# A change to a kernel

A Trainium2 kernel in Tile for eight cores. Each change is traced through the code before it is run; then its result is given, and at the end why.

## The inputs

From the reference program:

~~~python
D_MODEL = 2048
BATCH = 1
SEQ = 256
DEPTH = 2
N_EVEN = (DEPTH + 1) // 2
N_ODD = DEPTH // 2
A_KEY = 128
A_VAL = 128
A_HEADS = D_MODEL // A_VAL
A_KDIM = A_HEADS * A_KEY
A_WIDTH = A_HEADS * A_VAL
A_CHUNK = 64
A_F_MIN = 1e-6
B_HEAD_DIM = 64
B_WIDTH = D_MODEL
B_HEADS = B_WIDTH // B_HEAD_DIM
B_GROUPS = 4
B_STATE = 128
B_CONV = 4
B_CHUNK = 128
B_CONV_CH = B_WIDTH + 2 * B_GROUPS * B_STATE
EVEN_IN_SIZES = (A_KDIM, A_KDIM, A_WIDTH, A_WIDTH, B_WIDTH, B_CONV_CH, B_HEADS)
EVEN_IN = sum(EVEN_IN_SIZES)
EVEN_MIX = A_WIDTH + B_WIDTH
C_WIDTH = D_MODEL
C_KERNEL = 31
FFN_HIDDEN = -(-8 * D_MODEL // (3 * 256)) * 256
RMS_EPS = 1e-6
LN_EPS = 1e-5
kernel_name = 'hgrn2_mamba2_conformer_hybrid'
~~~

The reference program's inputs, by name, type and shape, before any split over the cores:

~~~text
x: bfloat16 [1, 256, 2048]
mix_pre_g: bfloat16 [2, 2048]
mix_post_g: bfloat16 [2, 2048]
ffn_pre_g: bfloat16 [2, 2048]
ffn_post_g: bfloat16 [2, 2048]
hgrn_lb_logits: bfloat16 [1, 2048]
even_w_in: bfloat16 [1, 2048, 13344]
hgrn_norm_g: bfloat16 [1, 2048]
ssd_conv_w: bfloat16 [1, 4, 3072]
ssd_conv_b: bfloat16 [1, 3072]
ssd_dt_bias: bfloat16 [1, 32]
ssd_a_log: bfloat16 [1, 32]
ssd_d: bfloat16 [1, 32]
ssd_norm_g: bfloat16 [1, 2048]
even_w_out: bfloat16 [1, 4096, 2048]
conf_w1: bfloat16 [1, 2048, 4096]
conf_b1: bfloat16 [1, 4096]
conf_dw_w: bfloat16 [1, 31, 2048]
conf_dw_b: bfloat16 [1, 2048]
conf_ln_g: bfloat16 [1, 2048]
conf_ln_b: bfloat16 [1, 2048]
conf_w2: bfloat16 [1, 2048, 2048]
conf_b2: bfloat16 [1, 2048]
ffn_w_gate: bfloat16 [2, 2048, 5632]
ffn_w_up: bfloat16 [2, 2048, 5632]
ffn_w_down: bfloat16 [2, 5632, 2048]
~~~

## The kernel

This version passes the check below. Parts that the changes do not touch are left out, as marked.

~~~python
import numpy as np
import ml_dtypes
import concourse.bass as bass
from concourse import mybir
BF = mybir.dt.bfloat16
F32 = mybir.dt.float32
I32 = mybir.dt.int32
I16 = mybir.dt.int16
ALU = mybir.AluOpType
ACT = mybir.ActivationFunctionType
GROUPS = [list(range(8))]
ALL8 = ("core_a", "core_b", "hbm")
LEVELS = (4, 8, 16, 32, 64, 128)
def input_shard_spec():
    return {
# ... lines 16 to 25 left out
        "ssd_dt_bias": (None, ALL8),
        "ssd_a_log": (None, ALL8),
        "ssd_d": (None, ALL8),
    }
def const_table():
    cols = {}
    parts = []
    at = 0
    def put(name, arr):
        nonlocal at
        cols[name] = (at, arr.shape[1])
        parts.append(arr.astype(np.float32).astype(ml_dtypes.bfloat16))
        at += arr.shape[1]
    i = np.arange(128)
    s, t = i[:, None], i[None, :]
    put("ident", (s == t))
    put("tri", (s <= t))
    put("sel", (s % 16 == i[None, :16]))
    put("m4", (s // 4 == t // 4) & (s <= t))
    for b in LEVELS[1:]:
        put("m%d" % b, (s // b == t // b) & (s % b < b // 2) & (t % b >= b // 2))
    return np.ascontiguousarray(np.concatenate(parts, axis=1)), cols
def kernel(tc, ins, outs):
    nc = tc.nc
    out = outs[0]
    ins = {n: v[tuple([slice(None)] * len(v.shape))] for n, v in ins.items()}
    pid = nc.partition_id()
    ctab, ccol = const_table()
    cdram = nc.inline_tensor(ctab, name="ctab")
    pair = np.zeros((8, 8), np.float32)
    for c in range(8):
        pair[c, (c // 2) * 2:(c // 2) * 2 + 2] = 1.0 / 512
    pdram = nc.inline_tensor(pair, name="pairtab")
    from contextlib import ExitStack
    es = ExitStack()
    with es:
        cp = es.enter_context(tc.sbuf_pool(name="const", bufs=1))
        wp = es.enter_context(tc.sbuf_pool(name="weights", bufs=13))
        ap_ = es.enter_context(tc.sbuf_pool(name="acts", bufs=1))
        st = es.enter_context(tc.sbuf_pool(name="small", bufs=2))
        pm = es.enter_context(tc.psum_pool(name="pmm", bufs=5))
        ps = es.enter_context(tc.psum_pool(name="psm", bufs=3))
        V, S, G, T, SY = nc.vector, nc.scalar, nc.gpsimd, nc.tensor, nc.sync
        def mmt(name="mm"):
            return pm.tile([128, 512], F32, name=name, tag="mm")
        def smt(name="sm"):
# ... lines 72 to 98 stand in the diff
            if dtype == F32:
                w = w.bitcast(F32)
            o, at = [], 0
            for n in sizes:
                o.append(w[:, at:at + n])
                at += n
            return o
        xt = wtile()[:].rearrange("p (a d) -> p a d", a=2)
        xv = ins["x"][0].rearrange("(a p) d -> p a d", p=128)
        for a in range(2):
            SY.dma_start(out=xt[:, a, :], in_=xv[:, a, :])
        cst = cp.tile([128, ctab.shape[1]], BF, name="cst")
        S.dma_start(out=cst[:], in_=cdram[:, :])
# ... lines 112 to 119 stand in the diff
            v = w[:].rearrange("p (k c) -> p k c", k=16)
            for k in range(0, 16, 8):
                SY.dma_start(out=v[:, k:k + 8, :width], in_=w_in[:, k:k + 8, bass.ds(base + pid * (step or width), width)])
            return v
        wf = load_in(2048, 256)
# ... lines 125 to 137 stand in the diff
        r_at = 0
        def prow(name, ap, n):
            nonlocal r_at
# ... lines 141 to 152 stand in the diff
        prow("b1g", ins["conf_b1"][0:1, bass.ds(2048 + pid * 256, 256)].rearrange("a (c p) -> (a c) p", p=128), 2)
        prow("lng", ins["conf_ln_g"].rearrange("a (c p) -> (a c) p", p=128), 2)
        prow("lnb", ins["conf_ln_b"].rearrange("a (c p) -> (a c) p", p=128), 2)
# ... lines 156 to 167 stand in the diff
        G.dma_start(out=psel[:], in_=pdram[bass.ds(pid, 1), :].broadcast_to([128, 8]))
        xo = wtile()[0:32, 0:2048]
        for a in range(2):
            G.dma_start(out=xo[16 * a:16 * a + 16, :], in_=ins["x"][0, bass.ds(pid * 16 + 128 * a, 16), :])
        wv = load_in(4096, 256)
        wz = load_in(8192, 256)
        wgt = load_in(6144, 256)
        wo_d = ins["even_w_out"][0]
        wo = []
        for j in range(2):
            w = wtile()[:].rearrange("p (k c) -> p k c", k=2)
            SY.dma_start(out=w, in_=wo_d[bass.ds(2048 * j + pid * 256, 256), :].rearrange("(k p) c -> p k c", p=128))
            wo.append(w)
        def load_ffn(l):
            g = ins["ffn_w_gate"][l].rearrange("(k p) c -> p k c", p=128)
            u = ins["ffn_w_up"][l].rearrange("(k p) c -> p k c", p=128)
            gu = []
            for j in range(2):
                pr = []
                for src in (g, u):
                    w = wtile()[:].rearrange("p (k c) -> p k c", k=16)
                    SY.dma_start(out=w, in_=src[:, :, j * 256:(j + 1) * 256])
                    pr.append(w)
                for c in range(2):
                    gu.append((pr[0][:, :, c * 128:(c + 1) * 128], pr[1][:, :, c * 128:(c + 1) * 128]))
            w = wtile()[:].rearrange("p (k c) -> p k c", k=16)
            SY.dma_start(out=w[:, :, 0:128], in_=g[:, :, 512:640])
            SY.dma_start(out=w[:, :, 128:256], in_=u[:, :, 512:640])
            gu.append((w[:, :, 0:128], w[:, :, 128:256]))
            w = wtile()[:].rearrange("p (k c) -> p k c", k=16)
            SY.dma_start(out=w[:, :, 0:64], in_=g[:, :, 640:704])
            SY.dma_start(out=w[:, :, 64:128], in_=u[:, :, 640:704])
            gu.append((w[:, :, 0:128], None))
            dn = []
            d = ins["ffn_w_down"][l]
            for j in range(2):
                w = wtile()[:].rearrange("p (k c) -> p k c", k=2)
                SY.dma_start(out=w, in_=d[j * 256:(j + 1) * 256, :].rearrange("(k p) c -> p k c", p=128))
                dn += [w[:, 0, :], w[:, 1, :]]
            w = wtile()[:].rearrange("p (k c) -> p k c", k=2)
            SY.dma_start(out=w[:, 0, :], in_=d[512:640, :])
            SY.dma_start(out=w[0:64, 1, :], in_=d[640:704, :])
            dn += [w[:, 0, :], w[0:64, 1, :]]
            return gu, dn
        idb = C("ident")
        selb = C("sel")
        trif = cp.tile([128, 128], F32, name="trif")
        V.tensor_copy(trif[:], C("tri"))
        onesM = cp.tile([128, 128], BF, name="onesM")
        V.memset(onesM[:], 1.0 / 2048)
        ones1 = cp.tile([128, 128], F32, name="ones1")
        V.memset(ones1[:], 1.0)
        onesb = cp.tile([1, 128], BF, name="onesb")
        V.memset(onesb[:], 1.0)
        u0T = wtile()[:].rearrange("p (k t) -> p k t", k=16)
        ss0 = st.tile([128, 2], F32, name="ss0")
# ... lines 224 to 250 stand in the diff
            T.transpose(tp[:, c, 0:5], stC[:, c * 128:(c + 1) * 128], idb[0:5, 0:5])
        V.tensor_copy(pC[:], tp[:, :, 0:5])
        def gvec(which, l):
# ... lines 254 to 278 stand in the diff
                T.matmul(pdt[:, a * 4:a * 4 + 4], lhsT=u0T[:, k, a * 128:(a + 1) * 128], rhs=wdt[:, k, :], start=(k == 0), stop=(k == 15))
        pq = mmt("pq")
# ... lines 281 to 297 stand in the diff
        dabs = st.tile([128, 8], F32, name="dabs")
# ... lines 299 to 310 stand in the diff
        T.matmul(pcs[:, 4:8], lhsT=trif[:], rhs=da[:, 1, :], start=False, stop=True)
        csT = cp.tile([128, 2, 4], F32, name="csT")
        V.tensor_copy(csT[:].rearrange("p a h -> p (a h)"), pcs[:, 0:8])
        L, Gm, XQ, XK = scratch(BF, [1536, 1536, 512, 512])
        L = L.rearrange("p (h c) -> p h c", h=4)
        Gm = Gm.rearrange("p (h c) -> p h c", h=4)
        for hd in range(4):
            pd = smt("pd")
            l0 = da[:, 0, hd:hd + 1].broadcast_to([128, 128])
            l1 = da[:, 1, hd:hd + 1].broadcast_to([128, 128])
            T.matmul(pd[:, 0:128], lhsT=l0, rhs=trif[:], start=True, stop=True)
            T.matmul(pd[:, 128:256], lhsT=l0, rhs=ones1[:, 0:128], start=True, stop=False)
            T.matmul(pd[:, 128:256], lhsT=l1, rhs=trif[:], start=False, stop=True)
            Dm = st.tile([128, 384], F32, name="Dm")
# ... lines 325 to 401 stand in the diff
            if b == 4:
# ... lines 403 to 408 stand in the diff
        T.matmul(pcb[:, 256:384], lhsT=BT[:, 128:256], rhs=CT[:, 128:256], start=True, stop=True)
        CB = ap_.tile([128, 384], BF, name="CB")
        V.tensor_tensor(CB[:, 0:128], pcb[:, 0:128], C("tri"), ALU.mult)
        V.tensor_copy(CB[:, 128:256], pcb[:, 128:256])
        V.tensor_tensor(CB[:, 256:384], pcb[:, 256:384], C("tri"), ALU.mult)
        V.tensor_tensor(Gm[:], L[:], CB[:].unsqueeze(1).broadcast_to([128, 4, 384]), ALU.mult)
        yz, osb, xx = scratch(F32, [512, 512, 1024])
        yz = yz.rearrange("p (a c) -> p a c", a=2)
        osb = osb.rearrange("p (a c) -> p a c", a=2)
        xx = xx.bitcast(BF)
        mixT = xx[:, 0:1024].rearrange("p (c t) -> p c t", c=4)
        xtok = xx[:, 1024:1536].rearrange("p (a c) -> p a c", a=2)
        xdt = xx[:, 1536:2048].rearrange("p (a c) -> p a c", a=2)
        for a in range(2):
            tpx = ps.tile([128, 2, 128], BF, name="tpx", tag="sm")
            for c in range(2):
                T.transpose(tpx[:, c, :], xbc[:, c, a * 128:(a + 1) * 128], idb[:])
# ... lines 426 to 431 stand in the diff
            for hd in range(4):
                o_ = py[:, hd * 64:(hd + 1) * 64]
                if a == 0:
                    T.matmul(o_, lhsT=Gm[:, hd, 0:128], rhs=xdt[:, 0, hd * 64:(hd + 1) * 64], start=True, stop=True)
                else:
                    T.matmul(o_, lhsT=Gm[:, hd, 128:256], rhs=xdt[:, 0, hd * 64:(hd + 1) * 64], start=True, stop=False)
                    T.matmul(o_, lhsT=Gm[:, hd, 256:384], rhs=xdt[:, 1, hd * 64:(hd + 1) * 64], start=False, stop=True)
            yd = st.tile([128, 256], F32, name="yd")
            V.tensor_tensor(yd[:].rearrange("p (h c) -> p h c", h=4), xtok[:, a, :].rearrange("p (h c) -> p h c", h=4),
                            dsk[:].unsqueeze(2).broadcast_to([128, 4, 64]), ALU.mult)
            V.tensor_tensor(yd[:], yd[:], py[:, 0:256], ALU.add)
            V.tensor_tensor(yz[:, a, :], yd[:], zs[:, a, :], ALU.mult)
            jk = st.tile([128, 256], F32, name="jk")
            S.activation(jk[:], yz[:, a, :], ACT.Square, accum_out=yss[:, a:a + 1])
        yall = cp.tile([128, 8, 2], F32, name="yall")
        def gather(dst, src, pattern="R p f -> S p R f"):
            with tc.collective(replica_groups=GROUPS, shared_outs=[dst], sems=1) as cc:
                (recv,) = cc.sems
                inc = cc.remote_dma_broadcast_einops(dst, src, remote_sem=recv, repeat=pattern)
                cc.wait_inc(recv, inc, acquire=[dst])
        gather(yall[:], yss[:])
        yms = st.tile([128, 2], F32, name="yms")
        ysel = st.tile([128, 8, 2], F32, name="ysel")
        V.tensor_tensor(ysel[:], yall[:], psel[:].unsqueeze(2).broadcast_to([128, 8, 2]), ALU.mult)
        V.tensor_reduce(yms[:], ysel[:].rearrange("p r a -> p a r"), mybir.AxisListType.X, ALU.add)
        yr = st.tile([128, 2], F32, name="yr")
        rsqrt(yr[:], yms[:], 2, 1e-6)
        def out_rows(lhs_of, rhs_list, nk, half, evac=("v", "s")):
            snd = ap_.tile([128, 2048], BF, name="snd", tag="snd", bufs=2)
            for n in range(4):
                po = mmt("po")
                for k in range(nk):
                    T.matmul(po[:], lhsT=lhs_of(k), rhs=rhs_list[k][:, n * 512:(n + 1) * 512], start=(k == 0), stop=(k == nk - 1))
                if n % 2:
                    V.tensor_copy(snd[:, n * 512:(n + 1) * 512], po[:])
                else:
                    S.copy(snd[:, n * 512:(n + 1) * 512], po[:])
            return snd
        def exchange(snd, half, l, which_post, which_pre, l_pre, bias=None, final=False):
            rx = ap_.tile([128, 2048], BF, name="rx", tag="rx", bufs=2)
            with tc.collective(replica_groups=GROUPS, shared_outs=[rx[:]], sems=1) as cc:
                (recv,) = cc.sems
                inc = cc.remote_dma_broadcast_einops(rx[:], snd[:], remote_sem=recv, rearrange="R (S p) f -> S (R p) f")
                cc.wait_inc(recv, inc, acquire=[rx[:]])
            mt = ps.tile([128, 16, 16], F32, name="mt", tag="sm")
            for k in range(16):
                T.matmul(mt[:, k, :], lhsT=rx[:, k * 128:(k + 1) * 128], rhs=selb[:], start=True, stop=True)
            m = mt[:]
            if bias is not None:
                mb = st.tile([128, 16, 16], F32, name="mb")
                V.tensor_tensor(mb[:], mt[:], bias.unsqueeze(2).broadcast_to([128, 16, 16]), ALU.add)
                m = mb[:]
            def meansq(src):
                sq = st.tile([128, 16, 16], BF, name="sq")
                S.activation(sq[:], src, ACT.Square)
                ssp = ps.tile([128, 16], F32, name="ssp", tag="sm")
                for k in range(16):
                    T.matmul(ssp[:], lhsT=onesM[:], rhs=sq[:, k, :], start=(k == 0), stop=(k == 15))
                return ssp
            def bc(r):
                return r[:].unsqueeze(1).broadcast_to([128, 16, 16])
            ssp = meansq(m)
            t1 = st.tile([128, 16, 16], F32, name="t1")
            V.tensor_tensor(t1[:], m, gvec(which_post, l).unsqueeze(2).broadcast_to([128, 16, 16]), ALU.mult)
            r = st.tile([128, 16], F32, name="rr")
            rsqrt(r[:], ssp[:], 16, 1e-6)
            V.tensor_tensor(t1[:], t1[:], bc(r), ALU.mult)
            hh = h[:, half, :, :]
            V.tensor_tensor(hh, hh, t1[:], ALU.add)
            u = st.tile([128, 16, 16], BF, name="u")
            if final:
                V.tensor_copy(u[:], hh)
            else:
                ssp = meansq(hh)
                hg = st.tile([128, 16, 16], F32, name="hg")
                V.tensor_tensor(hg[:], hh, gvec(which_pre, l_pre).unsqueeze(2).broadcast_to([128, 16, 16]), ALU.mult)
                r2 = st.tile([128, 16], F32, name="rr2")
                rsqrt(r2[:], ssp[:], 16, 1e-6)
                V.tensor_tensor(u[:], hg[:], bc(r2), ALU.mult)
# ... lines 511 to 516 stand in the diff
        for a in range(2):
            po = smt("poh")
            for hd in range(2):
                o_ = po[:, hd * 128:(hd + 1) * 128]
                if a == 0:
                    T.matmul(o_, lhsT=Sd[:, hd, 0, :], rhs=vtok[:, 0, hd * 128:(hd + 1) * 128], start=True, stop=True)
                else:
                    T.matmul(o_, lhsT=S01[:, hd, :], rhs=vtok[:, 0, hd * 128:(hd + 1) * 128], start=True, stop=False)
                    T.matmul(o_, lhsT=Sd[:, hd, 1, :], rhs=vtok[:, 1, hd * 128:(hd + 1) * 128], start=False, stop=True)
            for hd in range(2):
# ... lines 527 to 534 stand in the diff
                V.scalar_tensor_tensor(on[:, hd * 128:(hd + 1) * 128], osb[:, a, hd * 128:(hd + 1) * 128], onr[:, a * 2 + hd:a * 2 + hd + 1],
                                       gs[:, a, hd * 128:(hd + 1) * 128], ALU.mult, ALU.mult)
            V.tensor_scalar(on[:, 256:512], yz[:, a, :], yr[:, a:a + 1], None, ALU.mult)
            tpo = ps.tile([128, 4, 128], BF, name="tpo", tag="sm")
            for c in range(4):
                T.transpose(tpo[:, c, :], on[:, c * 128:(c + 1) * 128], idb[:])
            for c in range(4):
# ... lines 542 to 547 stand in the diff
                wg, wu = gu[j]
                pg_ = mmt("pgu")
                for i, w in enumerate((wg, wu)):
                    if w is None:
                        continue
# ... lines 553 to 567 stand in the diff
            w = wtile()[:].rearrange("p (k c) -> p k c", k=16)
            SY.dma_start(out=w, in_=w1d[:, :, bass.ds(2048 * j + pid * 256, 256)])
            w1.append(w)
# ... lines 571 to 578 stand in the diff
        lall = cp.tile([128, 2, 8, 2], F32, name="lall")
        for a in range(2):
            ut = uts[a]
            for c in range(2):
                pw = mmt("pw1")
                for j in range(2):
# ... lines 585 to 592 stand in the diff
                o_ = pcv[:, c * 128:(c + 1) * 128]
                T.matmul(o_, lhsT=onesb[:], rhs=dwb[:, c * 128:(c + 1) * 128], start=True, stop=False)
                for k in range(31):
                    T.matmul(o_, lhsT=cpad[:, c, a * 128 + k:a * 128 + k + 128], rhs=ddiag[:, k * 2 + c, :], start=False, stop=(k == 30))
            y = st.tile([128, 256], F32, name="yc")
            S.activation(y[:], pcv[:, 0:256], ACT.Identity, accum_out=lst[:, a, 0:1])
            jk = st.tile([128, 256], F32, name="jk")
            S.activation(jk[:], pcv[:, 0:256], ACT.Square, accum_out=lst[:, a, 1:2])
            gather(lall[:, a, :, :], lst[:, a, :])
            ls = st.tile([128, 2], F32, name="ls")
            V.tensor_reduce(ls[:], lall[:, a, :, :].rearrange("p r s -> p s r"), mybir.AxisListType.X, ALU.add)
            V.tensor_scalar(ls[:], ls[:], 1.0 / 2048, None, ALU.mult)
            var = st.tile([128, 1], F32, name="var")
            V.tensor_tensor(var[:], ls[:, 0:1], ls[:, 0:1], ALU.mult)
            V.tensor_tensor(var[:], ls[:, 1:2], var[:], ALU.subtract)
            V.tensor_scalar(var[:], var[:], 0.0, None, ALU.max)
            lr = st.tile([128, 1], F32, name="lr")
            rsqrt(lr[:], var[:], 1, 1e-5)
            yn = st.tile([128, 256], BF, name="yn")
            V.tensor_scalar(yn[:], y[:], ls[:, 0:1], lr[:], ALU.subtract, ALU.mult)
            tpc = ps.tile([128, 2, 128], BF, name="tpc", tag="sm")
# ... lines 614 to 620 stand in the diff
            snd = ffn(a, uts[a], gu1, dn1)
            hf = exchange(snd, a, 1, 3, None, None, final=True)
            fin = ap_.tile([128, 2048], BF, name="fin", tag="snd", bufs=2)
            hc = wtile()[:, 0:2048].rearrange("p (k r t) -> p k r t", k=16, r=8)
            V.tensor_copy(hc[:, 0:8].rearrange("p k r t -> p r k t"), hf[:, :, 0:8, :])
            G.tensor_copy(hc[:, 8:16].rearrange("p k r t -> p r k t"), hf[:, :, 8:16, :])
            hcf = hc[:].rearrange("p k r t -> p k (r t)")
            for q in range(2):
                tpf = pm.tile([128, 8, 128], BF, name="tpf", tag="mm")
                for k in range(8):
                    T.transpose(tpf[:, k, :], hcf[:, q * 8 + k, :], idb[:])
                if q:
                    V.tensor_copy(fin[:, q * 1024:(q + 1) * 1024], tpf[:].rearrange("p k t -> p (k t)"))
                else:
                    S.copy(fin[:, q * 1024:(q + 1) * 1024], tpf[:].rearrange("p k t -> p (k t)"))
            SY.dma_start(out=out[0, a * 128:(a + 1) * 128, :], in_=fin[:])
~~~

## The check

Each version is built for the chip and then run in the instruction-level simulator with its race detector on. The run must end, and the outputs must be finite and agree with the reference within bounds. A version can fail by a data race, a semaphore race, a deadlock, NaN or inf, wrong values, a read of memory that it has not written, or a refusal by the build. The simulator fills memory that was never written with NaN and refuses most reads of bytes that still belong to an earlier tile. Tile gives a tile its slot at its first write; tiles of one tag take their slots in the order in which the code first writes them, while other ready work may be reordered; a deadlock over slots is found when the kernel is built. The race detector takes semaphore waits and drains, with what follows from them, as order. Queue order serves between TensorE's matmuls and transposes, except in the row-tile case below; on another engine it does not order a compute instruction's write after an earlier compute instruction's read, whatever the distance. It also counts as data races, when nothing orders them, two engines on one PSUM bank and 32-partition quadrant, reads included; two matmuls from different row tiles of one tiling mode into one bank and quadrant; and two Pool instructions in which different Q7 cores both read or both write the same 16 partitions, the cores being counted from each operand's start partition. A wait on an engine's compute instruction covers its earlier compute instructions. Most reads of SBUF or PSUM bytes last written under another tensor's name are refused, padding included.

## Change 1, to the kernel above

~~~diff
--- before.py
+++ after.py
@@ -72,27 +72,15 @@
             return ps.tile([128, 512], F32, name=name, tag="sm")
         def wtile():
             return wp.tile([128, 4096], BF, name="w", tag="w")
-        def rsqrt(dst, ms, n, eps):
+        def rsqrt(dst, ms, n, eps, scale=1.0):
             x = st.tile([128, n], F32, name="rx_x", tag="rs_x%d" % n)
-            V.tensor_scalar(x[:], ms, eps, None, ALU.add)
-            yi = st.tile([128, n], I32, name="rx_i", tag="rs_i%d" % n)
-            V.tensor_scalar(yi[:], x[:].bitcast(I32), 1, None, ALU.logical_shift_right)
-            yj = st.tile([128, n], I32, name="rx_j", tag="rs_j%d" % n)
-            V.tensor_scalar(yj[:], yi[:], -1.0, 1597463007.0, ALU.mult, ALU.add)
-            y = yj[:].bitcast(F32)
-            xh = st.tile([128, n], F32, name="rx_h", tag="rs_h%d" % n)
-            V.tensor_scalar(xh[:], x[:], -0.5, None, ALU.mult)
-            for it in range(3):
-                a = st.tile([128, n], F32, name="rx_a", tag="rs_a%d" % n)
-                V.tensor_tensor(a[:], y, y, ALU.mult)
-                b = st.tile([128, n], F32, name="rx_b", tag="rs_b%d" % n)
-                V.tensor_tensor(b[:], a[:], xh[:], ALU.mult)
-                if it == 2:
-                    V.scalar_tensor_tensor(dst, b[:], 1.5, y, ALU.add, ALU.mult)
-                else:
-                    y2 = st.tile([128, n], F32, name="rx_y", tag="rs_y%d" % n)
-                    V.scalar_tensor_tensor(y2[:], b[:], 1.5, y, ALU.add, ALU.mult)
-                    y = y2[:]
+            S.activation(x[:], ms, ACT.Ln, bias=eps_ap[eps], scale=scale)
+            S.activation(dst, x[:], ACT.Exp, scale=-0.5)
+        eps_ap = {}
+        for e_ in (1e-6, 1e-5):
+            t_ = cp.tile([128, 1], F32, name="eps%d" % len(eps_ap))
+            V.memset(t_[:], e_)
+            eps_ap[e_] = t_[:]
         S.preload_act_table_set("natural_log_exp_and_others")
         def scratch(dtype, sizes):
             w = wtile()[:]
@@ -112,8 +100,9 @@
         def C(name):
             a, n = ccol[name]
             return cst[:, a:a + n]
-        gpre0 = ap_.tile([128, 2048], BF, name="gpre0", tag="snd", bufs=2)
-        S.dma_start(out=gpre0[:], in_=ins["mix_pre_g"][0:1, :].broadcast_to([128, 2048]))
+        stA = cp.tile([128, 128], BF, name="stA")
+        for i, nm in enumerate(("mix_pre_g", "mix_post_g", "ffn_pre_g", "ffn_post_g")):
+            S.dma_start(out=stA[32 * i:32 * i + 32, :], in_=ins[nm].rearrange("l (k p) -> (l k) p", p=128))
         w_in = ins["even_w_in"][0].rearrange("(k p) c -> p k c", p=128)
         def load_in(base, width, step=None):
             w = wtile()
@@ -125,13 +114,22 @@
         wdt = cp.tile([128, 16, 4], BF, name="wdt")
         SY.dma_start(out=wdt[:], in_=w_in[:, :, bass.ds(13312 + pid * 4, 4)])
         wq = load_in(0, 256)
-        wxs = load_in(10240, 256)
         wbc = wtile()[:].rearrange("p (k c) -> p k c", k=16)
         for j in range(2):
             SY.dma_start(out=wbc[:, :, j * 128:(j + 1) * 128], in_=w_in[:, :, bass.ds(12288 + 512 * j + (pid // 2) * 128, 128)])
-        stA = cp.tile([128, 128], BF, name="stA")
-        for i, nm in enumerate(("mix_pre_g", "mix_post_g", "ffn_pre_g", "ffn_post_g")):
-            G.dma_start(out=stA[32 * i:32 * i + 32, :], in_=ins[nm].rearrange("l (k p) -> (l k) p", p=128))
+        wxs = load_in(10240, 256)
+        dtb = cp.tile([128, 4], BF, name="dtb")
+        G.dma_start(out=dtb[:], in_=ins["ssd_dt_bias"].broadcast_to([128, 4]))
+        alog = cp.tile([128, 4], BF, name="alog")
+        G.dma_start(out=alog[:], in_=ins["ssd_a_log"].broadcast_to([128, 4]))
+        dsk = cp.tile([128, 4], BF, name="dsk")
+        G.dma_start(out=dsk[:], in_=ins["ssd_d"].broadcast_to([128, 4]))
+        stC = cp.tile([5, 512], BF, name="stC")
+        for r_, n_, nm in ((0, 4, "ssd_conv_w"), (4, 1, "ssd_conv_b")):
+            src = ins[nm][0] if n_ == 4 else ins[nm]
+            G.dma_start(out=stC[r_:r_ + n_, 0:256], in_=src[:, bass.ds(pid * 256, 256)])
+            G.dma_start(out=stC[r_:r_ + n_, 256:384], in_=src[:, bass.ds(2048 + (pid // 2) * 128, 128)])
+            G.dma_start(out=stC[r_:r_ + n_, 384:512], in_=src[:, bass.ds(2560 + (pid // 2) * 128, 128)])
         stB = cp.tile([128, 128], BF, name="stB")
         V.memset(stB[:], 0.0)
         rows = {}
@@ -141,12 +139,6 @@
             rows[name] = r_at
             G.dma_start(out=stB[r_at:r_at + n, :], in_=ap)
             r_at += n
-        stC = cp.tile([5, 512], BF, name="stC")
-        for r_, n_, nm in ((0, 4, "ssd_conv_w"), (4, 1, "ssd_conv_b")):
-            src = ins[nm][0] if n_ == 4 else ins[nm]
-            G.dma_start(out=stC[r_:r_ + n_, 0:256], in_=src[:, bass.ds(pid * 256, 256)])
-            G.dma_start(out=stC[r_:r_ + n_, 256:384], in_=src[:, bass.ds(2048 + (pid // 2) * 128, 128)])
-            G.dma_start(out=stC[r_:r_ + n_, 384:512], in_=src[:, bass.ds(2560 + (pid // 2) * 128, 128)])
         prow("ag", ins["hgrn_norm_g"].rearrange("a (c p) -> (a c) p", p=128), 2)
         prow("bg", ins["ssd_norm_g"].rearrange("a (c p) -> (a c) p", p=128), 2)
         prow("b1a", ins["conf_b1"][0:1, bass.ds(pid * 256, 256)].rearrange("a (c p) -> (a c) p", p=128), 2)
@@ -156,12 +148,6 @@
         prow("b2", ins["conf_b2"].rearrange("a (c p) -> (a c) p", p=128), 16)
         prow("dw", ins["conf_dw_w"][0].rearrange("k (c p) -> (k c) p", p=128), 62)
         assert r_at <= 128, r_at
-        dtb = cp.tile([128, 4], BF, name="dtb")
-        G.dma_start(out=dtb[:], in_=ins["ssd_dt_bias"].broadcast_to([128, 4]))
-        alog = cp.tile([128, 4], BF, name="alog")
-        G.dma_start(out=alog[:], in_=ins["ssd_a_log"].broadcast_to([128, 4]))
-        dsk = cp.tile([128, 4], BF, name="dsk")
-        G.dma_start(out=dsk[:], in_=ins["ssd_d"].broadcast_to([128, 4]))
         dwb = cp.tile([1, 256], BF, name="dwb")
         G.dma_start(out=dwb[:], in_=ins["conf_dw_b"])
         psel = cp.tile([128, 8], F32, name="psel")
@@ -224,27 +210,32 @@
         junk = ap_.tile([128, 2048], BF, name="junk", tag="rx", bufs=2)
         S.activation(junk[:], xt[:, 0, :], ACT.Square, accum_out=ss0[:, 0:1])
         junk2 = ap_.tile([128, 2048], BF, name="junk2", tag="rx", bufs=2)
-        V.scalar_tensor_tensor(junk2[:], xt[:, 1, :], 1.0 / 2048, xt[:, 1, :], ALU.mult, ALU.mult, accum_out=ss0[:, 1:2])
-        V.tensor_scalar(ss0[:, 0:1], ss0[:, 0:1], 1.0 / 2048, None, ALU.mult)
-        r0 = st.tile([128, 2], F32, name="r0")
-        rsqrt(r0[:], ss0[:], 2, 1e-6)
-        for a in range(2):
-            xs_ = ap_.tile([128, 2048], BF, name="xscaled", tag="ut", bufs=2)
-            V.scalar_tensor_tensor(xs_[:], xt[:, a, :], r0[:, a:a + 1], gpre0[:], ALU.mult, ALU.mult)
-            for q in range(2):
-                tp = pm.tile([128, 8, 128], BF, name="tp", tag="mm")
-                for k in range(8):
-                    T.transpose(tp[:, k, :], xs_[:, (q * 8 + k) * 128:(q * 8 + k + 1) * 128], idb[:])
-                if q == 0:
-                    V.tensor_copy(u0T[:, q * 8:q * 8 + 8, a * 128:(a + 1) * 128], tp[:])
-                else:
-                    S.copy(u0T[:, q * 8:q * 8 + 8, a * 128:(a + 1) * 128], tp[:])
+        V.scalar_tensor_tensor(junk2[:], xt[:, 1, :], 1.0, xt[:, 1, :], ALU.mult, ALU.mult, accum_out=ss0[:, 1:2])
         pA = cp.tile([128, 128], F32, name="pA")
         pB = cp.tile([128, 128], F32, name="pB")
-        for src, dst in ((stA, pA), (stB, pB)):
+        def param_transpose(src, dst):
             tp = ps.tile([128, 128], BF, name="tpp", tag="sm")
             T.transpose(tp[:], src[:], idb[:])
             V.tensor_copy(dst[:], tp[:])
+        param_transpose(stA, pA)
+        r0 = st.tile([128, 2], F32, name="r0")
+        xsc = []
+        for a in range(2):
+            rsqrt(r0[:, a:a + 1], ss0[:, a:a + 1], 1, 1e-6, scale=1.0 / 2048)
+            xs_ = ap_.tile([128, 2048], BF, name="xscaled", tag="ut", bufs=2)
+            V.tensor_scalar(xs_[:], xt[:, a, :], r0[:, a:a + 1], None, ALU.mult)
+            xsc.append(xs_)
+        for q in range(4):
+            tp = pm.tile([128, 4, 256], BF, name="tp", tag="mm")
+            for a in range(2):
+                for k in range(4):
+                    T.transpose(tp[:, k, a * 128:(a + 1) * 128], xsc[a][:, (q * 4 + k) * 128:(q * 4 + k + 1) * 128], idb[:])
+            for k in range(4):
+                kt = q * 4 + k
+                if k % 2 == 0:
+                    V.tensor_scalar(u0T[:, kt, :], tp[:, k, :], pA[:, kt:kt + 1], None, ALU.mult)
+                else:
+                    S.activation(u0T[:, kt, :], tp[:, k, :], ACT.Copy, scale=pA[:, kt:kt + 1])
         pC = cp.tile([128, 4, 5], F32, name="pC")
         tp = ps.tile([128, 4, 6], BF, name="tpp", tag="sm")
         for c in range(4):
@@ -254,25 +245,20 @@
             return pA[:, which * 32 + l * 16:which * 32 + l * 16 + 16]
         def pcol(name, c=0):
             return pB[:, rows[name] + c:rows[name] + c + 1]
-        h = cp.tile([128, 2, 16, 16], F32, name="h")
-        tp = ps.tile([128, 16, 32], BF, name="tph", tag="sm")
-        for k in range(16):
-            T.transpose(tp[:, k, :], xo[:, k * 128:(k + 1) * 128], idb[0:32, 0:32])
-        for a in range(2):
-            V.tensor_copy(h[:, a, :, :], tp[:, :, a * 16:(a + 1) * 16])
         cdiag = cp.tile([128, 16, 128], BF, name="cdiag")
         for k in range(4):
             for c in range(4):
                 V.tensor_scalar(cdiag[:, c * 4 + k, :], idb[:], pC[:, c, k:k + 1], None, ALU.mult)
-        ddiag = cp.tile([128, 62, 128], BF, name="ddiag")
-        for i in range(62):
-            G.tensor_scalar(ddiag[:, i, :], idb[:], pB[:, rows["dw"] + i:rows["dw"] + i + 1], None, ALU.mult)
         def proj_cm(dst, w, c):
             for k in range(16):
                 T.matmul(dst, lhsT=w[:, k, c * 128:(c + 1) * 128], rhs=u0T[:, k, :], start=(k == 0), stop=(k == 15))
+        act_order = tc.manual_schedule(engines={mybir.EngineType.Activation})
+        act_order.__enter__()
         pf = mmt("pf")
-        for c in range(2):
-            proj_cm(pf[:, c * 256:(c + 1) * 256], wf, c)
+        pf2 = mmt("pf2")
+        for k in range(16):
+            for c, p_ in ((0, pf), (1, pf2)):
+                T.matmul(p_[:, 0:256], lhsT=wf[:, k, c * 128:(c + 1) * 128], rhs=u0T[:, k, :], start=(k == 0), stop=(k == 15))
         pdt = smt("pdt")
         for a in range(2):
             for k in range(16):
@@ -281,17 +267,15 @@
         for c in range(2):
             proj_cm(pq[:, c * 256:(c + 1) * 256], wq, c)
         fc, ef, nl, B = scratch(F32, [512] * 4)
-        V.tensor_scalar(fc[:], pf[:], -30.0, None, ALU.max)
-        S.activation(ef[:], fc[:], ACT.Exp, scale=-1.0)
-        S.activation(nl[:], ef[:], ACT.Ln, bias=1.0)
+        for c, p_ in ((0, pf), (1, pf2)):
+            V.tensor_scalar(fc[:, c * 256:(c + 1) * 256], p_[:, 0:256], -30.0, None, ALU.max)
+        S.activation(ef, fc, ACT.Exp, scale=-1.0)
+        S.activation(nl, ef, ACT.Ln, bias=1.0)
         FLOOR = 13.815510557964274
-        V.tensor_scalar(nl[:], nl[:], FLOOR, None, ALU.min)
-        V.tensor_tensor_scan(B[:], ones1[:, 0:1].broadcast_to([128, 512]), nl[:], 0.0, ALU.mult, ALU.add)
-        r1 = fc
-        V.tensor_scalar(r1[:], ef[:], 1.0, None, ALU.add)
-        V.reciprocal(r1[:], r1[:])
         kk = ap_.tile([128, 512], BF, name="kk")
-        V.tensor_tensor(kk[:], ef[:], r1[:], ALU.mult)
+        V.tensor_tensor(fc, fc, nl, ALU.add)
+        V.tensor_scalar(nl, nl, FLOOR, None, ALU.min)
+        V.tensor_tensor_scan(B, ones1[:, 0:1].broadcast_to([128, 512]), nl, 0.0, ALU.mult, ALU.add)
         dx = st.tile([128, 8], F32, name="dx")
         V.tensor_tensor(dx[:].rearrange("p (a h) -> p a h", a=2), pdt[:, 0:8].rearrange("p (a h) -> p a h", a=2),
                         dtb[:].unsqueeze(1).broadcast_to([128, 2, 4]), ALU.add)
@@ -299,12 +283,31 @@
         V.scalar_tensor_tensor(dabs[:], dx[:], -1.0, dx[:], ALU.mult, ALU.min)
         S.activation(dabs[:], dabs[:], ACT.Exp)
         S.activation(dabs[:], dabs[:], ACT.Ln, bias=1.0)
+        aexp = st.tile([128, 4], F32, name="aexp")
+        S.activation(aexp[:], alog[:], ACT.Exp)
+        S.activation(kk[:], fc, ACT.Exp, scale=-1.0)
         dt = cp.tile([128, 2, 4], F32, name="dt")
         V.scalar_tensor_tensor(dt[:].rearrange("p a h -> p (a h)"), dx[:], 0.0, dabs[:], ALU.max, ALU.add)
-        aexp = st.tile([128, 4], F32, name="aexp")
-        S.activation(aexp[:], alog[:], ACT.Exp)
         da = cp.tile([128, 2, 4], F32, name="da")
         V.tensor_tensor(da[:], dt[:], aexp[:].unsqueeze(1).broadcast_to([128, 2, 4]), ALU.mult)
+        E = {}
+        Es = scratch(BF, [512] * 8)
+        Dl = ap_.tile([128, 512], F32, name="Dl", tag="Dl", bufs=2)
+        Bv = B.rearrange("p (b m) -> p b m", m=4)
+        V.tensor_tensor(Dl[:].rearrange("p (b m) -> p b m", m=4), Bv, Bv[:, :, 1:2].broadcast_to([128, 128, 4]), ALU.subtract)
+        for nm, sc in (("q4", -1.0), ("k4", 1.0)):
+            E[nm] = Es.pop()
+            S.activation(E[nm], Dl[:], ACT.Exp, scale=sc)
+        for n_, b in enumerate(LEVELS[1:] + (256,)):
+            m = b // 2
+            Dl = ap_.tile([128, 512], F32, name="Dl", tag="Dl", bufs=2)
+            Bv = B.rearrange("p (b h m) -> p b h m", h=2, m=m)
+            Dv = Dl[:].rearrange("p (b h m) -> p b h m", h=2, m=m)
+            ref = Bv[:, :, 0, m - 1:m].broadcast_to([128, 512 // b, m])
+            G.tensor_tensor(Dv[:, :, 0, :], Bv[:, :, 0, :], ref, ALU.subtract)
+            V.tensor_tensor(Dv[:, :, 1, :], ref, Bv[:, :, 1, :], ALU.subtract)
+            E[b] = Es.pop()
+            S.activation(E[b], Dl[:], ACT.Exp)
         pcs = smt("pcs")
         T.matmul(pcs[:, 0:4], lhsT=trif[:], rhs=da[:, 0, :], start=True, stop=True)
         T.matmul(pcs[:, 4:8], lhsT=ones1[:, 0:128], rhs=da[:, 0, :], start=True, stop=False)
@@ -325,77 +328,31 @@
             V.tensor_scalar(Dm[:, 0:256], pd[:, 0:256], csT[:, 0, hd:hd + 1], 0.0, ALU.subtract, ALU.max)
             V.tensor_scalar(Dm[:, 256:384], pd[:, 128:256], csT[:, 1, hd:hd + 1], 0.0, ALU.subtract, ALU.max)
             S.activation(L[:, hd, :], Dm[:], ACT.Exp, scale=-1.0)
-        E = {}
-        Es = scratch(BF, [512] * 8)
-        Dl = ap_.tile([128, 512], F32, name="Dl", tag="Dl", bufs=2)
-        Bv = B[:].rearrange("p (b m) -> p b m", m=4)
-        V.tensor_tensor(Dl[:].rearrange("p (b m) -> p b m", m=4), Bv, Bv[:, :, 1:2].broadcast_to([128, 128, 4]), ALU.subtract)
-        for nm, sc in (("q4", -1.0), ("k4", 1.0)):
-            E[nm] = Es.pop()
-            S.activation(E[nm][:], Dl[:], ACT.Exp, scale=sc)
-        for b in LEVELS[1:] + (256,):
-            m = b // 2
-            Dl = ap_.tile([128, 512], F32, name="Dl", tag="Dl", bufs=2)
-            Bv = B[:].rearrange("p (b h m) -> p b h m", h=2, m=m)
-            Dv = Dl[:].rearrange("p (b h m) -> p b h m", h=2, m=m)
-            ref = Bv[:, :, 0, m - 1:m].broadcast_to([128, 512 // b, m])
-            V.tensor_tensor(Dv[:, :, 0, :], Bv[:, :, 0, :], ref, ALU.subtract)
-            V.tensor_tensor(Dv[:, :, 1, :], ref, Bv[:, :, 1, :], ALU.subtract)
-            E[b] = Es.pop()
-            S.activation(E[b][:], Dl[:], ACT.Exp)
         S.preload_act_table_set("silu_and_others")
         qs = ap_.tile([128, 512], BF, name="qs")
         S.activation(qs[:], pq[:], ACT.Silu)
-        xpad = ap_.tile([128, 4, 259], BF, name="xpad")
-        V.memset(xpad[:, :, 0:3], 0.0)
-        for w, base in ((wxs, 0), (wbc, 2)):
-            px = mmt("px")
-            for c in range(2):
-                proj_cm(px[:, c * 256:(c + 1) * 256], w, c)
-            V.tensor_copy(xpad[:, base:base + 2, 3:259], px[:].rearrange("p (c t) -> p c t", c=2))
-        xbc = ap_.tile([128, 4, 256], BF, name="xbc")
-        for c in range(4):
-            pc = smt("pc")
-            for k in range(4):
-                T.matmul(pc[:, 0:256], lhsT=cdiag[:, c * 4 + k, :], rhs=xpad[:, c, k:k + 256], start=(k == 0), stop=(k == 3))
-            S.activation(xbc[:, c, :], pc[:, 0:256], ACT.Silu, bias=pC[:, c, 4:5])
-        vtok = ap_.tile([128, 2, 256], BF, name="vtok")
-        zs = ap_.tile([128, 2, 256], BF, name="zs")
-        gs = ap_.tile([128, 2, 256], BF, name="gs")
-        for a in range(2):
-            pv = mmt("pv")
-            for i, w in enumerate((wv, wz)):
-                for k in range(16):
-                    T.matmul(pv[:, i * 256:(i + 1) * 256], lhsT=u0T[:, k, a * 128:(a + 1) * 128], rhs=w[:, k, :], start=(k == 0), stop=(k == 15))
-            V.tensor_copy(vtok[:, a, :], pv[:, 0:256])
-            S.activation(zs[:, a, :], pv[:, 256:512], ACT.Silu)
-        pg = mmt("pg")
-        for a in range(2):
-            for k in range(16):
-                T.matmul(pg[:, a * 256:(a + 1) * 256], lhsT=u0T[:, k, a * 128:(a + 1) * 128], rhs=wgt[:, k, :], start=(k == 0), stop=(k == 15))
-        S.activation(gs[:].rearrange("p a c -> p (a c)"), pg[:], ACT.Silu)
         Sd = ap_.tile([128, 2, 2, 128], BF, name="Sd")
         S01 = ap_.tile([128, 2, 128], BF, name="S01")
-        for b in LEVELS + (256,):
+        def score_level(b):
             if b == 4:
-                V.tensor_tensor(XQ[:], qs[:], E["q4"][:], ALU.mult)
-                V.tensor_tensor(XK[:], kk[:], E["k4"][:], ALU.mult)
-                XKb, XQb = XK, XQ
+                V.tensor_tensor(XQ, qs[:], E["q4"], ALU.mult)
+                V.tensor_tensor(XK, kk[:], E["k4"], ALU.mult)
+                xk, xq = XK, XQ
             else:
                 m = b // 2
                 X = ap_.tile([128, 512], BF, name="X", tag="X", bufs=2)
-                vw = lambda t_: t_[:].rearrange("p (b h m) -> p b h m", h=2, m=m)
-                V.tensor_tensor(vw(X)[:, :, 0, :], vw(kk)[:, :, 0, :], vw(E[b])[:, :, 0, :], ALU.mult)
-                V.tensor_tensor(vw(X)[:, :, 1, :], vw(qs)[:, :, 1, :], vw(E[b])[:, :, 1, :], ALU.mult)
-                XKb = XQb = X[:]
+                vw = lambda t_: t_.rearrange("p (b h m) -> p b h m", h=2, m=m)
+                V.tensor_tensor(vw(X[:])[:, :, 0, :], vw(kk[:])[:, :, 0, :], vw(E[b])[:, :, 0, :], ALU.mult)
+                V.tensor_tensor(vw(X[:])[:, :, 1, :], vw(qs[:])[:, :, 1, :], vw(E[b])[:, :, 1, :], ALU.mult)
+                xk = xq = X[:]
             psS = smt("psS")
             if b == 256:
                 for hd in range(2):
-                    T.matmul(psS[:, hd * 128:(hd + 1) * 128], lhsT=XKb[:, hd * 256:hd * 256 + 128], rhs=XQb[:, hd * 256 + 128:hd * 256 + 256], start=True, stop=True)
+                    T.matmul(psS[:, hd * 128:(hd + 1) * 128], lhsT=xk[:, hd * 256:hd * 256 + 128], rhs=xq[:, hd * 256 + 128:hd * 256 + 256], start=True, stop=True)
                 V.tensor_copy(S01[:].rearrange("p h t -> p (h t)"), psS[:, 0:256])
-                continue
+                return
             for j in range(4):
-                T.matmul(psS[:, j * 128:(j + 1) * 128], lhsT=XKb[:, j * 128:(j + 1) * 128], rhs=XQb[:, j * 128:(j + 1) * 128], start=True, stop=True)
+                T.matmul(psS[:, j * 128:(j + 1) * 128], lhsT=xk[:, j * 128:(j + 1) * 128], rhs=xq[:, j * 128:(j + 1) * 128], start=True, stop=True)
             msk = C("m%d" % b).unsqueeze(1).broadcast_to([128, 4, 128])
             Sdv = Sd[:].rearrange("p h a t -> p (h a) t")
             pv3 = psS[:].rearrange("p (j t) -> p j t", j=4)
@@ -403,6 +360,34 @@
                 V.tensor_tensor(Sdv, pv3, msk, ALU.mult)
             else:
                 V.copy_predicated(Sdv, msk.bitcast(I16), pv3)
+        xpad = ap_.tile([128, 4, 259], BF, name="xpad")
+        V.memset(xpad[:, :, 0:3], 0.0)
+        xbc = ap_.tile([128, 4, 256], BF, name="xbc")
+        def conv_pair(w, base):
+            px = mmt("px")
+            for c in range(2):
+                proj_cm(px[:, c * 256:(c + 1) * 256], w, c)
+            V.tensor_copy(xpad[:, base:base + 2, 3:259], px[:].rearrange("p (c t) -> p c t", c=2))
+            for c in range(base, base + 2):
+                pc = smt("pc")
+                for k in range(4):
+                    T.matmul(pc[:, 0:256], lhsT=cdiag[:, c * 4 + k, :], rhs=xpad[:, c, k:k + 256], start=(k == 0), stop=(k == 3))
+                S.activation(xbc[:, c, :], pc[:, 0:256], ACT.Silu, bias=pC[:, c, 4:5])
+        score_level(4)
+        score_level(8)
+        conv_pair(wbc, 2)
+        for b in LEVELS[2:] + (256,):
+            score_level(b)
+        conv_pair(wxs, 0)
+        vtok = ap_.tile([128, 2, 256], BF, name="vtok")
+        zs = ap_.tile([128, 2, 256], BF, name="zs")
+        gs = ap_.tile([128, 2, 256], BF, name="gs")
+        def proj_tm(w):
+            p_ = mmt("ptm")
+            for a in range(2):
+                for k in range(16):
+                    T.matmul(p_[:, a * 256:(a + 1) * 256], lhsT=u0T[:, k, a * 128:(a + 1) * 128], rhs=w[:, k, :], start=(k == 0), stop=(k == 15))
+            return p_
         BT, CT = xbc[:, 2, :], xbc[:, 3, :]
         pcb = smt("pcb")
         T.matmul(pcb[:, 0:256], lhsT=BT[:, 0:128], rhs=CT, start=True, stop=True)
@@ -426,6 +411,13 @@
             V.tensor_copy(xtok[:, a, :], tpx[:].rearrange("p c t -> p (c t)"))
             V.tensor_tensor(xdt[:, a, :].rearrange("p (h c) -> p h c", h=4), xtok[:, a, :].rearrange("p (h c) -> p h c", h=4),
                             dt[:, a, :].unsqueeze(2).broadcast_to([128, 4, 64]), ALU.mult)
+        pv = proj_tm(wv)
+        V.tensor_copy(vtok[:].rearrange("p a c -> p (a c)"), pv[:])
+        pz = proj_tm(wz)
+        S.activation(zs[:].rearrange("p a c -> p (a c)"), pz[:], ACT.Silu)
+        pg = proj_tm(wgt)
+        S.activation(gs[:].rearrange("p a c -> p (a c)"), pg[:], ACT.Silu)
+        act_order.__exit__(None, None, None)
         yss = cp.tile([128, 2], F32, name="yss")
         for a in range(2):
             py = smt("py")
@@ -511,6 +503,17 @@
             ut = ap_.tile([128, 8, 256], BF, name="ut", tag="ut", bufs=2)
             gather(ut[:], u[:].rearrange("p k t -> p (k t)"))
             return ut[:].rearrange("p r (k t) -> p r k t", k=16)
+        h = cp.tile([128, 2, 16, 16], F32, name="h")
+        tp = ps.tile([128, 16, 32], BF, name="tph", tag="sm")
+        for k in range(16):
+            T.transpose(tp[:, k, :], xo[:, k * 128:(k + 1) * 128], idb[0:32, 0:32])
+        for a in range(2):
+            V.tensor_copy(h[:, a, :, :], tp[:, :, a * 16:(a + 1) * 16])
+        param_transpose(stB, pB)
+        ddiag = cp.tile([128, 62, 128], BF, name="ddiag")
+        def build_ddiag(lo, hi):
+            for i in range(lo, hi):
+                V.tensor_scalar(ddiag[:, i, :], idb[:], pB[:, rows["dw"] + i:rows["dw"] + i + 1], None, ALU.mult)
         uts = [None, None]
         oss = cp.tile([128, 4], F32, name="oss")
         onr = st.tile([128, 4], F32, name="onr")
@@ -527,8 +530,7 @@
                 jk = st.tile([128, 128], F32, name="jk2")
                 S.activation(jk[:], po[:, hd * 128:(hd + 1) * 128], ACT.Square, accum_out=oss[:, a * 2 + hd:a * 2 + hd + 1])
             V.tensor_copy(osb[:, a, :], po[:, 0:256])
-        V.tensor_scalar(oss[:], oss[:], 1.0 / 128, None, ALU.mult)
-        rsqrt(onr[:], oss[:], 4, 1e-6)
+        rsqrt(onr[:], oss[:], 4, 1e-6, scale=1.0 / 128)
         for a in range(2):
             on = st.tile([128, 512], BF, name="on")
             for hd in range(2):
@@ -542,6 +544,10 @@
                 V.tensor_scalar(mixT[:, c, a * 128:(a + 1) * 128], tpo[:, c, :], pcol("ag" if c < 2 else "bg", c % 2), None, ALU.mult)
             snd = out_rows(lambda k: mixT[:, k, a * 128:(a + 1) * 128], [wo[0][:, 0, :], wo[0][:, 1, :], wo[1][:, 0, :], wo[1][:, 1, :]], 4, a)
             uts[a] = exchange(snd, a, 0, 1, 2, 0)
+        def sigmoid(t, x):
+            S.activation(t, x, ACT.Exp, scale=-1.0)
+            S.activation(t, t, ACT.Ln, bias=1.0)
+            S.activation(t, t, ACT.Exp, scale=-1.0)
         def ffn(half, ut, gu, dn):
             hT = ap_.tile([128, 6, 128], BF, name="hT", tag="hT", bufs=2)
             for j in range(6):
@@ -553,15 +559,19 @@
                     for k in range(16):
                         T.matmul(pg_[:, i * 128:(i + 1) * 128], lhsT=w[:, k, :], rhs=ut[:, :, k, :], start=(k == 0), stop=(k == 15))
                 n = 128 if j < 5 else 64
-                sg = st.tile([128, 128], BF, name="sg")
-                S.activation(sg[0:n, :], pg_[0:n, 0:128], ACT.Silu)
                 up = pg_[:, 128:256] if j < 5 else pg_[64:128, 0:128]
-                V.tensor_tensor(hT[0:n, j, :], sg[0:n, :], up, ALU.mult)
+                gc = st.tile([128, 128], F32, name="gc")
+                V.tensor_scalar(gc[0:n, :], pg_[0:n, 0:128], -40.0, None, ALU.max)
+                sg = st.tile([128, 128], F32, name="sg")
+                sigmoid(sg[0:n, :], gc[0:n, :])
+                V.tensor_tensor(gc[0:n, :], gc[0:n, :], up, ALU.mult)
+                V.tensor_tensor(hT[0:n, j, :], gc[0:n, :], sg[0:n, :], ALU.mult)
             return out_rows(lambda k: hT[:, k, :] if k < 5 else hT[0:64, 5, :], dn, 6, half)
         gu, dn = load_ffn(0)
         for a in range(2):
             snd = ffn(a, uts[a], gu, dn)
             uts[a] = exchange(snd, a, 0, 3, 0, 1)
+            build_ddiag(31 * a, 31 * a + 31)
         w1d = ins["conf_w1"][0].rearrange("(k p) c -> p k c", p=128)
         w1 = []
         for j in range(2):
@@ -571,8 +581,6 @@
         w2 = wtile()[:].rearrange("p (k c) -> p k c", k=2)
         SY.dma_start(out=w2, in_=ins["conf_w2"][0].rearrange("(k p) c -> p k c", p=128))
         gu1, dn1 = load_ffn(1)
-        b1gh = cp.tile([128, 2], F32, name="b1gh")
-        V.tensor_scalar(b1gh[:], pB[:, rows["b1g"]:rows["b1g"] + 2], 0.5, None, ALU.mult)
         cpad = ap_.tile([128, 2, 286], BF, name="cpad")
         V.memset(cpad[:, :, 0:30], 0.0)
         lst = cp.tile([128, 2, 2], F32, name="lst")
@@ -585,8 +593,8 @@
                     for k in range(16):
                         T.matmul(pw[:, j * 128:(j + 1) * 128], lhsT=w1[j][:, k, c * 128:(c + 1) * 128], rhs=ut[:, :, k, :], start=(k == 0), stop=(k == 15))
                 th = st.tile([128, 128], F32, name="th")
-                S.activation(th[:], pw[:, 128:256], ACT.Tanh, bias=b1gh[:, c:c + 1], scale=0.5)
-                V.tensor_scalar(th[:], th[:], 0.5, 0.5, ALU.mult, ALU.add)
+                V.tensor_scalar(th[:], pw[:, 128:256], pcol("b1g", c), -40.0, ALU.add, ALU.max)
+                sigmoid(th[:], th[:])
                 V.scalar_tensor_tensor(cpad[:, c, 30 + a * 128:30 + (a + 1) * 128], pw[:, 0:128], pcol("b1a", c), th[:], ALU.add, ALU.mult)
             pcv = smt("pcv")
             for c in range(2):
@@ -614,7 +622,12 @@
             cT = st.tile([128, 2, 128], BF, name="cT")
             for c in range(2):
                 T.transpose(tpc[:, c, :], yn[:, c * 128:(c + 1) * 128], idb[:])
-                S.activation(cT[:, c, :], tpc[:, c, :], ACT.Silu, bias=pcol("lnb", c), scale=pcol("lng", c))
+                lx = st.tile([128, 128], F32, name="lx")
+                V.tensor_scalar(lx[:], tpc[:, c, :], pcol("lng", c), pcol("lnb", c), ALU.mult, ALU.add)
+                lc = st.tile([128, 128], F32, name="lc")
+                V.tensor_scalar(lc[:], lx[:], -40.0, None, ALU.max)
+                sigmoid(lc[:], lc[:])
+                V.tensor_tensor(cT[:, c, :], lx[:], lc[:], ALU.mult)
             snd = out_rows(lambda k: cT[:, k, :], [w2[:, 0, :], w2[:, 1, :]], 2, a)
             uts[a] = exchange(snd, a, 1, 1, 2, 1, bias=pB[:, rows["b2"]:rows["b2"] + 16])
         for a in range(2):
~~~

### Trace

1. Hunks in order.
 - `rsqrt` becomes `Ln` then `Exp` on ScalarE; two `eps` tiles are added in `cp`.
 - `gpre0` is removed; `stA` loads move to the ScalarE queue; small loads are reordered and `wbc` goes before `wxs`.
 - Input norm: scale folded into `rsqrt`; transposes go into `[128, 4, 256]` BF tiles of tag `mm`; the pre gain moves to `pA` columns.
 - `pf` splits into `pf` and `pf2`; ScalarE gets a `manual_schedule` region; `kk` comes from an `Exp`.
 - `E` moves before `L`, half of `Dl` goes to GpSimd; score levels, convolutions and projections are reordered.
 - `h`, `pB`, `ddiag` move later; `ddiag` goes to VectorE.
 - `Silu`/`Tanh` in the FFN and conformer become `sigmoid`; new tiles `gc`, `lx`, `lc`; `b1gh` is removed.

2. `rsqrt`: exp(-0.5·ln(scale·ms + eps)) is the wanted value. The bias is a `[128,1]` F32 tile written by `V.memset(t_[:], e_)`, and ACTIVATE takes such a pointer. Keys used are 1e-6 and 1e-5, both present. Scales: 1/2048 for `ss0` (its old multiplies are gone, and `junk2` now uses 1.0), 1/128 for `oss`, 1.0 for `ssp` (already averaged by `onesM`), for `yms` (`psel` holds 1/512) and for `var`. All match. The two eps tiles carry names `eps0` and `eps1`; if the tag were the variable `t_`, one slot would serve both for ever. The explicit name is different per tile, in the same way as `name="jk2"` beside `name="jk"` under variable `jk`; they are read as separate tags.

3. Does any ACTIVATE meet a wrong table? After `silu_and_others` the code now runs `Ln`. The Trainium skill (ScalarE: Activation LUTs) says a back-end pass puts a load before each activation that needs one, so switches cost time only.

4. Input norm. `stA` row 32·0 + 0·16 + k is `mix_pre_g` layer 0, so `pA[:, kt]` is the gain for channel block kt. First trip q=0: kt 0..3; last q=3: kt 12..15. `param_transpose(stA, pA)` precedes. `tp` is 4·256·2 = 2048 bytes, one bank. Each transpose has 128 unit-step columns, even and 4-byte aligned. VectorE reads even k and ScalarE odd k of the same bank: would that collide? Tile serialises any same-bank pair of two engines within a tensor, so they are ordered. `xsc` keeps two tiles alive in tag `ut` with bufs=2: exactly enough.

5. `pf`/`pf2` interleave two accumulation groups over k, but in separate PSUM tiles, hence separate banks; `start` of one cannot clear the other. `fc` receives both halves, columns 0..255 and 256..511.

6. `kk`: `fc + nl` is f + ln(1+e^-f), and its negative exponential is e^-f/(1+e^-f), the old `ef * r1`. The add reads `nl` before the `FLOOR` minimum overwrites it, in code order with Tile tracking. `fc` is not overwritten before `kk` reads it. At the clamp f=-30 the cancellation error stays tiny.

7. `E`: `Es` has 8 pieces; pops are q4, k4 and 8, 16, 32, 64, 128, 256, eight in all. At b=8, m=4, 64 blocks; at b=256, m=128, 2 blocks. GpSimd writes half 0 and VectorE half 1 of `Dl`, all in SBUF, disjoint; ScalarE's read waits for both through Tile. All Pool operands start at partition 0, so each Q7 core stays in its own 16 partitions.

8. Tag `w`, 13 slots: xt, wf, wq, wbc, wxs, xo, wv, wz, wgt, wo0, wo1, u0T, fc-scratch are 1..13. `Es` is 14 and takes xt's slot after `xs_`; `L` is 15 after `pf`/`pf2`; `yz` is 16 after `pq`. ScalarE's fixed order writes `Es` before `L`, the same order as the allocation. `xo` now lives until `h`, but nothing before `h` needs its slot. `load_ffn(0)` asks for 9 tiles, 17..25; releases of wbc, wxs, wv, wz, wgt, u0T, `B`, `Es`, `L` and xo come from earlier work. No cycle.

9. Does the ScalarE region deadlock over PSUM? Its order is ef, nl, dabs, aexp, kk, E, L, qs, xbc 2–3, xbc 0–1, zs, gs. Tag `mm` (5): pf, pf2, pq, px, px, then ptm tiles; `pq` waits for qs, which depends only on earlier work. Tag `sm` (3): psS freed by VectorE, pc by the same ScalarE order. Each first write follows code order and each release depends on earlier entries. Closed by the matching order of `score_level` and `conv_pair` calls.

10. Moved reads. `pcb` reads xbc 2 and 3, `tpx` reads 0 and 1, both after their `conv_pair`. `copy_predicated` for b≥8 follows `score_level(4)`, which fills all of `Sd`. `h` and `pB` are filled before the first `exchange` call and before `pcol("ag")`. `build_ddiag` runs 0..30, then 31..61: all 62 before `pcv`. `dtb`, `alog`, `dsk`, `stC` are loaded earlier than before.

11. `sigmoid` is exp(-ln(1+e^-x)), clamped at -40: e^40 ≈ 2.4e17 is finite. FFN: gc·up·sg is silu·up; at j=5 the PSUM operand starts at 64 and the SBUF one at 0, only one SBUF input, rows 0..63. Conformer gate: b1g added once, no half, matching the dropped tanh form. `lx` is written for full rows before `lc`; its unclamped value multiplies the sigmoid. Two pointer scalars are both F32.

12. Space, per partition. `w`: 106496. `acts`: snd, rx, ut 24576; kk 1024, Dl 4096, qs 1024, xpad 2072, xbc 2048, vtok/zs/gs 3072, Sd 1024, S01 512, X 2048, CB 768, hT 3072, cpad 1144: 46480. `const`: ddiag 15872, cdiag 4096, cst 2080, h 2048, the rest 5208: 29304. `small`: 14252 each, 28504 doubled. Total 210784; rounding small tiles up to 32 bytes adds about 760, giving 211544. The limit is about 208 KiB, some 212,800 bytes, so about 1.3 KB is left. The old Newton tags gave space back; growth is under 2 KB. It fits, narrowly.

13. Weighing: no certain fault is found. The riskiest new access is the shared reading of `tp` by VectorE and ScalarE in one bank, closed by Tile's same-bank ordering; the residual risks are the thin space margin and the unseen behaviour of `manual_schedule`. The forecast is that the version passes.

Verdict before the run: it passes the check (chance of passing: 79 in 100).

### Result

The version passed the check.

## Why change 1 passed

A near version deadlocked:

~~~text
concourse.bass_interp.DeadlockException: Deadlock detected!
Tile eps_121 (needed by I-122, InstMemset from kernel.py::82) is waiting for a slot of tag 'eps' (without tag= or offset=, a tile's tag is its name) of pool 'const' (bufs=1); all of that tag's slots are held by eps_119.
If the tiles on a line above must be live at the same time, raise bufs= for their tag or give some of them another tag.
Core 0, ins I-2064, InstActivation from kernel.py::77 deadlocked waiting for instruction I-122, InstMemset from kernel.py::82 to complete in instruction I-2064
[cut]
~~~

From that version to this one:

~~~diff
--- before.py
+++ after.py
@@ -79,5 +79,5 @@
         eps_ap = {}
         for e_ in (1e-6, 1e-5):
-            t_ = cp.tile([128, 1], F32, name="eps")
+            t_ = cp.tile([128, 1], F32, name="eps%d" % len(eps_ap))
             V.memset(t_[:], e_)
             eps_ap[e_] = t_[:]
~~~

The easiest place to break was the new bias table. `eps_ap` builds two tiles in one loop from pool `const`, opened with `bufs=1`, and both must stay live: `rsqrt` reads `bias=eps_ap[eps]` for 1e-6 from the input norm to the last `exchange`, and for 1e-5 in the layer norm between them.

The line that keeps it right is `name="eps%d" % len(eps_ap)`: the dictionary grows between trips, so the names are `eps0` and `eps1`. The deciding rule comes from the message: without `tag=` or `offset=` a tile's tag is its name, and tiles of one tag share that tag's `bufs` slots.

With `name="eps"` both tiles had tag `eps` and one slot. `eps_119` held it, so I-122, the `V.memset` of `eps_121`, could not get a slot, and the activation I-2064 waited for I-122. I-2064 is likely the layer norm's `Ln` with 1e-5: later `Ln` calls in `exchange` still read the 1e-6 tile, so its slot could not be released first. The message does not name that pair.

The pass settles nothing about the chip.

The trace in hindsight. The forecast was right. Step 2 decided it: it asked whether one slot would serve both eps tiles and closed on the differing names. That reading of the tag rule was partly a guess; the near version's message confirms that the name is the tag. Step 13 ranked the shared bank of `tp` and the space margin above it. The pass settles two open doubts: the space margin, whose parts recount to 210784 bytes before rounding, and the `manual_schedule` region, whose behaviour step 9 could only assume.

To carry over. When a change adds long-lived constant tiles in a loop to a pool with `bufs=1`, check that each trip gives its tile its own name or tag, and whether an earlier tile is still read after a later one is first needed.
